# A change to a kernel

A Trainium2 kernel in Tile. Each change is traced through the code before it is run; then its result is given, and at the end why.

## The inputs

From the reference program:

~~~python
D_MODEL = 1024
BATCH = 1
SEQ = 256
DEPTH = 2
GRID_W = 64
CTX_LEN = 256
NORM_EPS = 1e-6
FFN_DIM = 4 * D_MODEL
HEAD_DIM = 64
RWKV_DIM = D_MODEL // 2
RWKV_HEADS = RWKV_DIM // HEAD_DIM
DECAY_LORA = 64
AAA_LORA = 64
GATE_LORA = 128
RWKV_COLS = 3 * RWKV_DIM + DECAY_LORA + AAA_LORA + GATE_LORA
RWKV_GN_EPS = 64e-5
DIFF_V = 2 * HEAD_DIM
DIFF_HEADS = (D_MODEL // 2) // DIFF_V
DIFF_QK = DIFF_HEADS * 2 * HEAD_DIM
DIFF_COLS = 2 * DIFF_QK + DIFF_HEADS * DIFF_V
HYB_IN = RWKV_COLS + DIFF_COLS
MIX_WIDTH = RWKV_DIM + DIFF_HEADS * DIFF_V
Q_BLOCK = 128
ROPE_BASE = 10000.0
ROPE_AXIS = HEAD_DIM // 2
D_INNER = 2 * D_MODEL
SSD_HEAD_DIM = 64
SSD_HEADS = D_INNER // SSD_HEAD_DIM
SSD_GROUPS = 8
SSD_HPG = SSD_HEADS // SSD_GROUPS
D_STATE = 128
CONV_W = 5
CONV_DIM = D_INNER + 2 * SSD_GROUPS * D_STATE
SSD_IN = D_INNER + CONV_DIM + SSD_HEADS
CHUNK = 128
N_EVEN = (DEPTH + 1) // 2
N_ODD = DEPTH // 2
_first_inputs = first_inputs
_narrow_inputs = first_inputs
def setup_inputs(seed=0):
    out = dict(first_inputs(seed))
    for name, value in second_inputs(seed + 1).items():
        if name != "x":
            out[name + "_2"] = value
    return out
def setup_inputs(seed=0):
    import zlib
    import numpy as np
    out = dict(_drawn_inputs(seed))
    spreads = {}
    factors = {'qk_gain_2': 5.211, 'cmp_pos_2': 3.993, 'sinks_2': 11.474, 'conv_b_2': 5.532}
    for name, (base, spread) in spreads.items():
        noise = np.random.default_rng([zlib.crc32(name.encode()), seed]).standard_normal(out[name].shape)
        drawn = base * np.exp(spread * noise) if base else spread * noise
        out[name] = jnp.asarray(drawn.astype(out[name].dtype))
    for name, factor in factors.items():
        out[name] = (out[name] * factor).astype(out[name].dtype)
    return out
~~~

## The kernel

This version passes the check below. Parts that the changes do not touch are left out, as marked.

~~~python
import math
import numpy as np
import concourse.bass as bass
import concourse.tile as tile
from concourse import mybir
F32 = mybir.dt.float32
I32 = mybir.dt.int32
F32R = mybir.dt.float32r
AF = mybir.ActivationFunctionType
ALU = mybir.AluOpType
AX = mybir.AxisListType
PSUM = bass.MemoryType.PSUM
MUL, ADD, SUB, MAX, MIN = ALU.mult, ALU.add, ALU.subtract, ALU.max, ALU.min
T = 256
D = 1024
KT = 8
# ... lines 17 to 94 left out
def layout(inp):
    g = {k: np.asarray(v) for k, v in inp.items()}
    A = {}
# ... lines 98 to 107 left out
    order = [np.concatenate([np.arange(6144, 6176)] * 4)]
# ... lines 109 to 120 left out
    order = [np.concatenate([fc, off['a_gate'] + ar(24)] + [fc] * 12)]
# ... lines 122 to 183 left out
    cs = consts()
# ... lines 185 to 187 left out
def weave(*streams):
    live = [[g, w, 0.0] for g, w in streams]
    while live:
        s = min(live, key=lambda s: s[2] / s[1])
        try:
            c = next(s[0])
            s[2] += c
            yield c
        except StopIteration:
            live.remove(s)
def drain(g):
    for _ in g:
        pass
class Act:
    def __init__(self, hi, lo):
        self.hi, self.lo = hi, lo
class Kern:
# ... lines 205 to 212 left out
    def tl(self, pool, shape, tag, dt=F32, **k):
        return pool.tile(shape, dt, name=self.nm(tag), tag=tag, **k)
    def pool(self, name, bufs=1, side=None, **k):
        p = self.tc.alloc_tile_pool(name=name, bufs=bufs, side=side, **k)
        return p
    def dump(self, name, ap):
        if self.dbg is not None:
            self.dbg(name, ap)
    def C(self, name):
        for i, c in enumerate(self.cc):
            if name in c:
                o, w = c[name]
                return self.cst[i][:, o:o + w]
# ... lines 226 to 229 left out
    def V(self, name, j=None):
        o, w = self.vc[name]
        return self.vec[:, o:o + w] if j is None else self.vec[:, o + j:o + j + 1]
    def PSt(self, tag='mm'):
        return self.tl(self.ps[tag], [128, 512], 'ps' + tag)
    def banks(self, **tags):
        for p in reversed(self.ps.values()):
            p.release()
        self.ps = {t: self.pool('ps' + t, bufs=n, space=PSUM) for t, n in tags.items()}
# ... lines 239 to 241 left out
        self.ps = {}
        self.banks(mm=4, w=4)
# ... lines 244 to 250 left out
        self.ones = self.tl(G, [128, 128], 'ones')
# ... lines 252 to 254 left out
        self.eps = {}
# ... lines 256 to 262 left out
        nc.scalar.activation(th, cc, AF.Tanh, scale=0.5)
# ... lines 264 to 275 left out
    def wraw(self, name, b, cols=1024, ring=None):
        raw = self.tl(ring, [128, KT, cols // KT], 'raw0', bufs=8) if ring else \
            self.tl(self.W, [128, KT, cols // KT], 'raw', bufs=4)
        src = self.A[name]
        src = src[b] if not isinstance(b, tuple) else src[b[0], b[1]]
        self.nc.sync.dma_start(raw, src.rearrange("p (k c) -> p k c", k=KT))
        return raw
    def wsplit(self, raw):
        nc = self.nc
        hi = self.tl(self.W, [128, KT, 128], 'whi', F32R, bufs=2)
        lo = self.tl(self.W, [128, KT, 128], 'wlo', F32R, bufs=2)
        n = raw.shape[1]
        nc.scalar.activation(hi[:, :n], raw, AF.Copy)
        nc.vector.tensor_tensor(lo[:, :n], raw, hi[:, :n].bitcast(F32), SUB)
        return hi, lo
    def mm3(self, ps, whi, wlo, act, n0, n1, start=True, stop=True, ks=range(KT)):
        nc = self.nc
        ks = list(ks)
        for i, k in enumerate(ks):
            nc.tensor.matmul(ps, whi[:, k], act.hi[k][:, n0:n1], start=start and i == 0, stop=False)
            nc.tensor.matmul(ps, whi[:, k], act.lo[k][:, n0:n1], start=False, stop=False)
        for i, k in enumerate(ks):
            nc.tensor.matmul(ps, wlo[:, k], act.hi[k][:, n0:n1], start=False,
                             stop=stop and i == len(ks) - 1)
    def proj(self, name, b, act, n0, n1):
        hi, lo = self.wsplit(self.wraw(name, b))
        ps = self.PSt('mm')[:, :n1 - n0]
        self.mm3(ps, hi, lo, act, n0, n1)
        return ps
    def projs(self, out, name, b, act, n0, n1):
        nc = self.nc
        whi, wlo = self.wsplit(self.wraw(name, b))
        ps = self.PSt('mm')[:, :n1 - n0]
        runs = [(w, a, k) for k in range(KT) for w, a in ((whi, act.hi), (whi, act.lo))]
        runs += [(wlo, act.hi, k) for k in range(KT)]
        for i, (w, a, k) in enumerate(runs):
            nc.tensor.matmul(ps, w[:, k], a[k][:, n0:n1], start=i == 0, stop=i == len(runs) - 1)
            if i % 6 == 5 and i < len(runs) - 1:
                yield 6 * (n1 - n0) / 2400
        out.append(ps)
        yield 6 * (n1 - n0) / 2400
    def adas(self, l, b0, b1, ring=None):
# ... lines 318 to 341 left out
    def ada(self, *a, **k):
        drain(self.adas(*a, **k))
    def stat(self, out, sq, heads=False):
        self.nc.tensor.matmul(out, sq, self.C('two' if heads else 'one'), start=True, stop=True)
    def rsq(self, ps, n, inv, eps, X):
        nc = self.nc
        q = math.sqrt(1.5)
        v, y, t = (self.tl(X, [128, 32], f'rq{c}', bufs=2)[:, :n] for c in 'vyt')
        yi = y.bitcast(I32)
        nc.vector.tensor_scalar(v, ps, inv, -0.5 * eps, op0=MUL, op1=ADD)
        nc.vector.tensor_scalar(yi, v.bitcast(I32), 1, 2, op0=ALU.logical_shift_left,
                                op1=ALU.logical_shift_right)
        nc.vector.tensor_scalar(yi, yi, -1, 0x5f3759df - 0x400000, op0=MUL, op1=ADD)
        nc.vector.tensor_tensor(t, y, y, MUL)
        nc.vector.tensor_tensor(t, t, v, MUL)
        nc.vector.scalar_tensor_tensor(y, t, 1.5, y, op0=ADD, op1=MUL)
        nc.vector.tensor_tensor(t, y, y, MUL)
        nc.vector.scalar_tensor_tensor(t, t, q, v, op0=MUL, op1=MUL)
        nc.vector.scalar_tensor_tensor(v, t, 2.5 / q, t, op0=ADD, op1=MUL)
        nc.vector.scalar_tensor_tensor(y, v, 1.875, y, op0=ADD, op1=MUL)
        return y
    def spread(self, out, y):
        self.nc.tensor.transpose(out, y.to_broadcast([128, 128]), self.C('ident'))
    def rms(self, xs, X, mid=None):
        nc = self.nc
        ns = len(xs)
        ps = self.PSt('w')[:, :2 * ns]
# ... lines 369 to 379 left out
        pr = self.PSt('w')[:, :T * ns]
# ... lines 381 to 383 left out
    def mod_act(self, l, which, streams, P, X, mid=None, late=None):
        nc = self.nc
        N = T * len(streams)
        hi = [self.tl(P, [128, N], 'hhi', F32R, bufs=KT) for _ in range(KT)]
        lo = [self.tl(P, [128, N], 'hlo', F32R, bufs=KT) for _ in range(KT)]
        xs = [(self.xl, self.xc)[j] for j in streams]
        pr = self.rms(xs, X, mid)
# ... lines 391 to 426 left out
    def split(self, hi, lo, f):
        self.nc.scalar.activation(hi, f, AF.Copy)
        self.nc.vector.tensor_tensor(lo, f, hi.bitcast(F32), SUB)
    def hybrid(self):
# ... lines 431 to 435 left out
        X = self.pool('X0')
# ... lines 437 to 442 left out
        X = self.X = self.pool('X')
# ... lines 444 to 511 left out
        self.banks(mm=2, w=2, x=1, s=1, ya=2)
# ... lines 513 to 516 left out
        drain(weave((self.rwkv_units(), 230.0), (self.diff_attention(act), 180.0)))
# ... lines 518 to 520 left out
        self.banks(mm=4, w=4)
# ... lines 522 to 527 left out
        qkv, state = [], dict(values=0, heads=0)
# ... lines 529 to 542 left out
        dense = projections()
# ... lines 544 to 556 left out
        ps = self.PSt('w')[:, :2]
        nc.tensor.matmul(ps, self.ones, t, start=True, stop=True)
# ... lines 559 to 567 left out
        nc, P = self.nc, self.DF
        ident = self.C('ident')
# ... lines 570 to 625 left out
        sq = self.tl(P, [128, 512], 'e', bufs=1)
        nc.scalar.activation(sq, o, AF.Square)
        yield 0.6
        ps = self.PSt('w')[:, :4]
# ... lines 630 to 633 left out
        pr = self.PSt('w')
# ... lines 635 to 684 left out
    def unit_steps(self, hf, tt):
        nc, U = self.nc, self.U
        ident = self.C('ident')
        H = [slice(0, 64), slice(64, 128)]
# ... lines 689 to 692 left out
        for s in range(8):
# ... lines 694 to 703 left out
            if S is not None:
                for q, j, d in QS:
                    nc.tensor.matmul(px[H[d], j], ar[:, q, 0], S[:, q], start=False, stop=True,
                                     skip_group_check=True)
# ... lines 708 to 716 left out
            if s < 7:
                pS = self.PSt('s')[:, :256].rearrange("p (q c) -> p q c", q=4)
                if S is not None:
                    for h in range(2):
                        nc.tensor.matmul(pS[H[h]], ident[H[h], H[h]], S[H[h], :, H[h]], start=True, stop=False,
                                         skip_group_check=True)
# ... lines 723 to 728 left out
                pc = self.pcol[:, 2 * hf:2 * hf + 2, :, s].rearrange("p j d -> p (j d)")
# ... lines 730 to 733 left out
            py = self.PSt('ya')[:, :256].rearrange("p (q c) -> p q c", q=4)
# ... lines 735 to 742 left out
            for d in range(2):
                c = (s % 4) if d == 0 else 3 - s % 4
                o = self.y[hf][:, :, 256 * (s // 4) + 64 * c:256 * (s // 4) + 64 * c + 64]
                src = py.rearrange("p (j d) c -> p j d c", d=2)[:, :, d]
                if d:
                    src = src[:, :, ::-1]
# ... lines 749 to 756 left out
    def inverse(self, tt):
# ... lines 758 to 794 left out
        for half in range(2):
            ms = slice(16 * half, 16 * half + 16)
            pt = self.PSt('ya').rearrange("p (m t) -> p m t", m=16)
# ... lines 798 to 804 left out
    def rwkv_prep(self, p, k, r, v, yk, wdad, wt, wup, aup, ha0, hka, oka, hrk, Q, X):
        nc = self.nc
        hf, j = p // 2, p % 2
        ident = self.C('ident')
# ... lines 809 to 825 left out
        ps = self.PSt('w')
# ... lines 827 to 851 left out
        ps = self.PSt('w')
        nc.tensor.matmul(ps, self.C('blk64'), t1, start=True, stop=True)
        nc.vector.tensor_tensor(self.bonus[p], ps, v, MUL)
        for d in range(2):
# ... lines 856 to 860 left out
            nc.scalar.activation(w.rearrange("p a b -> p (a b)"), pw, AF.Tanh, scale=0.5)
            nc.vector.tensor_scalar(w, w, 1.0, None, op0=ADD)
            for s in range(2):
                pg = self.PSt('w').rearrange("p (t k c) -> p t k c", t=2, k=2)
                for dt in range(2):
                    nc.tensor.matmul(pg[:, dt], w[:, 2 * s + (dt if d == 0 else 1 - dt)],
                                     self.C(f'tri{d}'), start=True, stop=True)
                eP = self.tl(X, [128, 2, 2, 128], 'eP', bufs=2)
                eN = self.tl(X, [128, 2, 128], 'eN', bufs=2)
                nc.scalar.activation(eP, pg, AF.Exp, scale=-0.5 * DEC)
                nc.scalar.activation(eN, pg[:, :, 0], AF.Exp, scale=0.5 * DEC)
# ... lines 872 to 875 left out
                def src(t):
# ... lines 877 to 882 left out
                nc.vector.tensor_tensor(out(ar, 0), src(kk), ev(eP[:, :, 1]), MUL)
                nc.vector.tensor_tensor(out(ar, 1), src(r), ev(eP[:, :, 0]), MUL)
                nc.vector.scalar_tensor_tensor(out(bk, d), src(b2s[d]), 0.5, ev(eN), op0=MUL, op1=MUL)
                nc.vector.tensor_tensor(out(bk, 1 - d), src(kms[d]), ev(eN), MUL)
                ps = self.PSt('w').rearrange("p (s c) -> p s c", s=4)
                for c in range(4):
                    nc.tensor.transpose(ps[:, c], bk[:, c].rearrange("p k t -> p (k t)"), ident)
                bt = self.tl(X, [128, 4, 128], 'bt', bufs=2)
                nc.scalar.activation(bt, ps, AF.Copy)
                cs = slice(4 * s, 4 * s + 4)
                nc.gpsimd.dma_start(self.bkd[hf][:, j, d, cs], bk.rearrange("p s k c -> p s (k c)"))
                nc.gpsimd.dma_start(self.ard[hf][:, j, d, cs], ar)
                nc.gpsimd.dma_start(self.btd[hf][:, j, d, cs], bt)
    def group_norm(self, hf):
        nc, X = self.nc, self.R
        ident = self.C('ident')
        y = self.y[hf]
        st = self.PSt('w')[:, :16]
        for j in range(2):
            pm = self.PSt('w')
            nc.tensor.matmul(pm, self.blkm, y[:, j], start=True, stop=True)
            nc.vector.tensor_tensor(y[:, j], y[:, j], pm, SUB)
            yield 1.0
        for j in range(2):
            sq = self.tl(X, [128, 512], 'gsq', bufs=1)
            nc.scalar.activation(sq, y[:, j], AF.Square)
            for t in range(4):
                self.stat(st[:, 8 * j + 2 * t:8 * j + 2 * t + 2], sq[:, 128 * t:128 * t + 128], heads=True)
            yield 1.0
        r = self.rsq(st, 16, 1.0 / 64, 64e-5, X)
        yield 2.0
        for j in range(2):
            p = 2 * hf + j
            yx = self.tl(X, [128, 4, 2, 64], 'gsq', bufs=1)
            nc.vector.tensor_copy(yx, r[:, 8 * j:8 * j + 8].rearrange("p (t h) -> p t h", h=2)[:, :, :, None]
                                  .to_broadcast([128, 4, 2, 64]))
            pr = self.PSt('w')
            for t in range(4):
                nc.tensor.transpose(pr[:, 128 * t:128 * t + 128], yx[:, t].rearrange("p h c -> p (h c)"), ident)
            nc.vector.tensor_tensor(y[:, j], y[:, j], pr, MUL)
            nc.vector.tensor_scalar(y[:, j], y[:, j], self.V('ln_w', p), self.V('ln_b', p), op0=MUL, op1=ADD)
# ... lines 924 to 927 left out
            self.dump(f'ao{p}', y[:, j])
            yield 2.0
    def hyb_out(self):
# ... lines 931 to 934 left out
        Z = self.pool('Z')
        hi = [self.tl(Z, [128, 512], 'zhi', F32R, bufs=8) for _ in range(8)]
        lo = [self.tl(Z, [128, 512], 'zlo', F32R, bufs=8) for _ in range(8)]
        for h in range(4):
            self.split(hi[4 + h], lo[4 + h], self.o[h])
        for j in range(2):
            self.split(hi[j], lo[j], self.y[0][:, j])
        drain(self.group_norm(1))
        for j in range(2):
            self.split(hi[2 + j], lo[2 + j], self.y[1][:, j])
        order = [4, 5, 6, 7, 0, 1, 2, 3]
        act = Act(hi, lo)
        for b in range(8):
            whi, wlo = self.wsplit(self.wraw('hyout', b))
            ps = self.PSt('mm')
            self.mm3(ps, whi, wlo, act, 0, 512, ks=order)
            self.residual(b, ps, 0, 2, [(1, 0), (0, T)])
        self.dump('xl1', self.xl[0])
        self.dump('xc1', self.xc[1])
        Z.release()
    def residual(self, b, ps, l, m, parts):
        for j, c in parts:
            x = self.xk((self.xl, self.xc)[j], b)
            self.nc.vector.scalar_tensor_tensor(x, ps[:, c:c + T], self.mod[l][:, 8 * m + b, j:j + 1], x,
                                                op0=MUL, op1=ADD)
    def mlp(self, l, streams):
        nc = self.nc
        N = T * len(streams)
        P = self.pool('mlp')
        X = self.pool('X1')
# ... lines 965 to 967 left out
        parts = [(j, T * i) for i, j in enumerate(streams)]
        for fb in range(4):
            hi = [self.tl(Hp, [128, N], 'hi', F32R, bufs=12) for _ in range(8)]
            lo = [self.tl(Hp, [128, N], 'lo', F32R, bufs=12) for _ in range(8)]
            for i in range(8):
                ps = self.proj(f'w1{l}', 8 * fb + i, act, 0, N)
                r = self.tl(Hp, [128, N], 'r', bufs=2)
                nc.scalar.activation(r, ps, AF.Relu)
                f = self.tl(Hp, [128, N], 'f', bufs=2)
                nc.vector.tensor_tensor(f, r, r, MUL)
                self.split(hi[i], lo[i], f)
            h = Act(hi, lo)
            for b in range(8):
                ps = self.proj(f'w2{l}', (fb, b), h, 0, N)
                self.residual(b, ps, l, 5, parts)
        Hp.release()
        P.release()
        self.dump(f'xl_mlp{l}', self.xl[0])
    def softplus(self, x, P):
        nc = self.nc
        sh = list(x.shape)
        u = self.tl(P, sh, 'spu')
        s = self.tl(P, sh, 'sps')
        q = self.tl(P, sh, 'spq')
        nc.scalar.activation(u, x, AF.Abs)
        nc.scalar.activation(u, u, AF.Exp, scale=-1.0)
        nc.vector.tensor_scalar(s, u, 2.0, None, op0=ADD)
        nc.vector.reciprocal(s, s)
        nc.vector.tensor_tensor(s, s, u, MUL)
        nc.vector.tensor_tensor(q, s, s, MUL)
        nc.vector.tensor_scalar(u, q, 1.0 / 17, None, op0=MUL)
        for k in range(7, 0, -1):
            nc.vector.scalar_tensor_tensor(u, u, 1.0 / (2 * k + 1), q, op0=ADD, op1=MUL)
        nc.vector.scalar_tensor_tensor(u, u, 1.0, s, op0=ADD, op1=MUL)
        nc.vector.tensor_scalar(x, x, 0.0, None, op0=MAX)
        nc.vector.scalar_tensor_tensor(x, u, 2.0, x, op0=MUL, op1=ADD)
    def ssd(self):
        nc = self.nc
        ident = self.C('ident')
        Hs = self.pool('S1h', side='right')
        X = self.pool('X1')
        act = self.mod_act(1, 0, [1, 0], Hs, X)
        X.release()
        self.XC.release()
        Z = self.pool('Z1')
        P = self.pool('S1')
        self.load_consts(2, P)
        yhi = [self.tl(Z, [128, T], 'yhi', F32R, bufs=16) for _ in range(16)]
        ylo = [self.tl(Z, [128, T], 'ylo', F32R, bufs=16) for _ in range(16)]
        cw = self.tl(P, [128, 32, 5], 'cw')
# ... lines 1018 to 1192 stand in the diff
        pr = self.rms([self.xl], X)
        for k in range(KT):
            x = self.xk(self.xl, k)
            nc.vector.scalar_tensor_tensor(x, x, self.V('nfg', k), pr, op0=MUL, op1=MUL)
        X.release()
        self.dump('x2', self.xl[0])
    def norm_act(self, gain, P, X):
        nc = self.nc
        hi = [self.tl(P, [128, T], 'hhi', F32R, bufs=KT) for _ in range(KT)]
        lo = [self.tl(P, [128, T], 'hlo', F32R, bufs=KT) for _ in range(KT)]
        pr = self.rms([self.xl], X)
        todo = []
        for k in range(KT):
            f = self.tl(X, [128, T], 'mf', bufs=4)
            nc.vector.scalar_tensor_tensor(f, self.xk(self.xl, k), self.V(gain, k), pr, op0=MUL, op1=MUL)
            nc.scalar.activation(hi[k], f, AF.Copy)
            todo.append((lo[k], f, 0.0, hi[k]))
            if len(todo) > 1:
                self.low(*todo.pop(0))
        for t in todo:
            self.low(*t)
        return Act(hi, lo)
    def gelu(self, u, P, tag):
        nc = self.nc
        t = self.tl(P, list(u.shape), tag, bufs=2)
        nc.scalar.activation(t, u, AF.Square)
        nc.vector.tensor_scalar(t, t, 0.044715, 1.0, op0=MUL, op1=ADD)
        nc.vector.tensor_tensor(t, t, u, MUL)
        nc.scalar.activation(t, t, AF.Tanh, scale=math.sqrt(2.0 / math.pi))
        nc.vector.scalar_tensor_tensor(t, t, 1.0, u, op0=ADD, op1=MUL)
        return t
    def block2(self):
        nc, A = self.nc, self.A
        ident = self.C('ident')
        H = [slice(0, 64), slice(64, 128)]
        Hb = self.pool('B2h', side='right')
        P = self.pool('B2')
        X = self.pool('X3')
# ... lines 1231 to 1233 left out
        Y = self.pool('B2a')
        blkm = self.tl(P, [128, 128], 'blkm')
        nc.vector.tensor_scalar(blkm, self.C('blk64'), 1.0 / 64, None, op0=MUL)
        g8 = self.tl(P, [128, 6], 'g8')
        nc.vector.tensor_scalar(g8, self.V('qkg'), 0.125, None, op0=MUL)
# ... lines 1239 to 1245 left out
        for i, n in enumerate(('oha', 'ohb')):
            ps = self.PSt('w')[:8, :384]
            nc.tensor.matmul(ps, tab[:, 8 * i:8 * i + 8], self.C(n)[:33], start=True, stop=True)
            f = self.tl(P, [8, 384], f'f{i}')
            nc.scalar.activation(f, ps, AF.Copy)
            nc.gpsimd.dma_start(fd[8 * i:8 * i + 8], f[:, None, :].to_broadcast([8, 128, 384]))
# ... lines 1252 to 1260 left out
        def pj():
            ps = self.proj('win2', blk[0], act, 0, T)
            blk[0] += 1
            return ps
        ps = pj()
        gl = self.tl(Y, [32, T], 'gl')
        nc.scalar.activation(gl, ps[:32], AF.Tanh, scale=0.5)
        nc.vector.tensor_scalar(gl, gl, 0.5, 0.5, op0=MUL, op1=ADD)
        gT = self.tl(P, [128, 2, 32], 'gT')
        pt = self.PSt('w')[:, :64].rearrange("p (a b) -> p a b", a=2)
        for i in range(2):
            nc.tensor.transpose(pt[:, i], gl[:, 128 * i:128 * i + 128], ident[0:32, 0:32])
        nc.vector.tensor_copy(gT, pt)
        nfb = self.tl(Y, [64, 1], 'nfb')
        nc.vector.tensor_scalar(nfb, self.V('fb')[:64], -1.0, None, op0=MUL)
        lf = self.tl(Y, [64, T], 'lf')
        nc.scalar.activation(lf, ps[:64], AF.Identity, scale=-1.0, bias=nfb)
        self.softplus(lf, Y)
        one = self.tl(Y, [64, T], 'one')
        nc.vector.memset(one, 1.0)
        cf = self.tl(Y, [64, T], 'cf')
        nc.vector.tensor_tensor_scan(cf, one, lf, 0.0, MUL, SUB)
# ... lines 1283 to 1288 left out
        o8 = self.C('oh8')
        nc.vector.tensor_copy(fr[0:8], o8[0:8, :, None].to_broadcast([8, 8, T]))
        nc.vector.tensor_tensor(fr[32:40], cf[32:40, None, :].to_broadcast([8, 8, T]),
                                o8[32:40, :, None].to_broadcast([8, 8, T]), MUL)
        kw = []
        for kv in range(2):
            w = self.tl(Y, [128, 16, 32], f'kw{kv}')
            nc.gpsimd.memset(w, 0.0)
            nc.vector.tensor_copy(w[:, :, 30:31], self.V('cpos')[:, 16 * kv:16 * kv + 16, None])
            for g in range(2):
                ps = pj()
                for par in range(2):
                    src = bass.AP(tensor=ps.tensor, offset=ps[H[par], par:par + 1].offset,
                                  ap=[ps[H[par]].ap[0], [2, 16], [16, 15]])
                    nc.vector.tensor_copy(w[H[par], :, 15 * g:15 * g + 15], src)
            kw.append(w)
        ph = self.PSt('w')[:, :256]
        for kv in range(2):
            for b in range(4):
                raw = self.wraw('cw1', (kv, b)).rearrange("p a b -> p (a b)").rearrange("p (k c) -> p k c", k=4)
                for i in range(4):
                    l = 4 * b + i
                    g = 2 * kv + l % 2
                    nc.tensor.matmul(ph[32 * g:32 * g + 32], kw[kv][:, l], raw[:, i], start=l < 2, stop=l >= 14)
        hs = self.tl(Y, [128, 256], 'hs')
        nc.scalar.activation(hs, ph, AF.Copy)
        pt = self.PSt('w')[:, :256].rearrange("p (c k r n) -> p c k r n", c=2, k=2, r=2)
        for c in range(2):
            nc.tensor.transpose(pt[:, c].rearrange("p k r n -> p (k r n)"), hs[:, 128 * c:128 * c + 128], ident)
        hT = self.tl(Y, [128, 2, 2, 32], 'hT')
        nc.vector.tensor_reduce(hT, pt.rearrange("p c k r n -> p c k n r"), AX.X, ADD)
        hp = self.tl(Y, [128, 2, 2, 32], 'hp')
        nc.vector.tensor_tensor(hp, hT, hT[:, :, :, 30:31].to_broadcast([128, 2, 2, 32]), ADD)
# ... lines 1322 to 1331 left out
        def qknorm(ps, gain, out, n):
            sq = self.tl(Y, [128, T], 'qsq', bufs=2)[:, :n]
            nc.scalar.activation(sq, ps, AF.Square)
            pm = self.PSt('w')[:, :n]
            nc.tensor.matmul(pm, blkm, sq, start=True, stop=True)
            nc.scalar.activation(sq, pm, AF.Ln, bias=self.eps[1e-6])
            nc.scalar.activation(sq, sq, AF.Exp, scale=-0.5)
            nc.vector.scalar_tensor_tensor(out, ps, gain, sq, op0=MUL, op1=MUL)
        kcmp = self.tl(P, [128, 16], 'kcmp')
        qknorm(pk, self.V('qkg', 1), kcmp, 16)
# ... lines 1342 to 1347 left out
        nc.scalar.activation(vcmp[:15], pv[:15], AF.Copy)
        Y.release()
        Y = self.pool('B2y')
        def tokens(ps, tag):
            x = self.tl(Y, [128, T], 'vx', bufs=2)
            nc.scalar.activation(x, ps, AF.Copy)
            pt = self.PSt('w')[:, :T]
            for i in range(2):
                nc.tensor.transpose(pt[:, 128 * i:128 * i + 128], x[:, 128 * i:128 * i + 128], ident)
# ... lines 1357 to 1368 left out
        def probs(q, k, r, bias, sink_h=None, gate=None, extra=None):
# ... lines 1370 to 1396 left out
            pt = self.PSt('w')[:, :384]
# ... lines 1398 to 1405 left out
        pc = [None, None]
        for g in range(2):
# ... lines 1408 to 1427 left out
            for i, (a, b) in enumerate(((0, 7), (8, 23))):
                pt = self.PSt('w').rearrange("p (c q) -> p c q", c=4)
# ... lines 1430 to 1434 left out
        def finish(br, c, po):
            hi = self.tl(P, [128, T], f'ohi{br}{c}', F32R)
            lo = self.tl(P, [128, T], f'olo{br}{c}', F32R)
# ... lines 1438 to 1442 left out
        for c in range(4):
            po = self.PSt('mm')[:, :T]
            for g in range(2):
                h = 4 * g + c
                nc.tensor.matmul(po[H[g], :128], vcmp[:7, g], pc[g][:7, 0, c], start=True, stop=False,
                                 skip_group_check=True)
                nc.tensor.matmul(po[H[g], 128:], vcmp[:15, g], pc[g][:15, 1, c], start=False, stop=False,
                                 skip_group_check=True)
# ... lines 1451 to 1459 left out
        for c in range(4):
            po = self.PSt('mm')[:, :T]
# ... lines 1462 to 1469 left out
        for c in range(4):
            po = self.PSt('mm')[:, :T]
# ... lines 1472 to 1476 left out
        Y = self.pool('B2z')
        hi = [self.tl(Y, [128, T], f'chi{b}', F32R) for b in range(8)]
        lo = [self.tl(Y, [128, T], f'clo{b}', F32R) for b in range(8)]
        for b2 in range(4):
            accs = [self.tl(Y, [128, T], f'acc{i}', bufs=2) for i in range(2)]
            for br in range(3):
                whi, wlo = self.wsplit(self.wraw('wbr2', (br, b2)))
# ... lines 1484 to 1513 left out
    def ffn2(self):
        nc = self.nc
        P = self.pool('F2')
        X = self.pool('X4')
        act = self.norm_act('nffn', P, X)
        X.release()
        Y = self.pool('F2y')
        hi = [self.tl(P, [128, T], f'fhi{i}', F32R) for i in range(22)]
        lo = [self.tl(P, [128, T], f'flo{i}', F32R) for i in range(22)]
        cw = self.V('cw2v').rearrange("p (a b) -> p a b", a=22)
        for i in range(22):
            ps = self.proj('wg2', i, act, 0, T)
            pp = self.tl(Y, [128, T + 2], 'pp', bufs=2)
# ... lines 1527 to 1536 left out
        for b in range(8):
            ps = self.PSt('mm')[:, :T]
            for f in range(3):
                n = 8 if f < 2 else 6
                raw = self.wraw('wd2', (f, b)) if f < 2 else self.wraw6('wd2b', b)
                whi, wlo = self.wsplit(raw)
# ... lines 1543 to 1549 left out
    def wraw6(self, name, b):
        raw = self.tl(self.W, [128, KT, 128], 'raw', bufs=4)[:, :6]
# ... lines 1552 to 1583 left out
~~~

## The check

Each version is built for the chip and then run in the instruction-level simulator with its race detector on. The run must end, and the outputs must be finite and agree with the reference within bounds. A version can fail by a data race, a semaphore race, a deadlock, NaN or inf, wrong values, a read of memory that it has not written, or a refusal by the build. The simulator fills memory that was never written with NaN and refuses most reads of bytes that still belong to an earlier tile. Tile gives a tile its slot at its first write; tiles of one tag take their slots in the order in which the code first writes them, while other ready work may be reordered; a deadlock over slots is found when the kernel is built.

## Change 1, to the kernel above

~~~diff
--- before.py
+++ after.py
@@ -1018,175 +1018,216 @@
         cb = self.tl(P, [128, 32], 'cb')
         nc.vector.tensor_scalar(cw.rearrange("p a b -> p (a b)"), self.V('cw'), 0.5, None, op0=MUL)
         nc.vector.tensor_scalar(cb, self.V('cb'), 0.5, None, op0=MUL)
-        m256 = self.tl(P, [128, 128], 'm256')
-        nc.vector.memset(m256, 1.0 / 256)
+        self.banks(mm=4, w=3, y=1)
         D = self.pool('S2')
         ps = self.proj('ssdin', 0, act, 0, 512)
-        dt = self.tl(D, [64, 512], 'dt')
-        nc.scalar.activation(dt, ps[:64], AF.Identity, bias=self.V('dtb')[:64])
-        self.softplus(dt, D)
+        raw = self.tl(D, [64, 512], 'raw')
+        nc.scalar.activation(raw, ps[:64], AF.Identity, bias=self.V('dtb')[:64])
         an = self.tl(D, [64, 1], 'an')
         nc.scalar.activation(an, self.V('alog')[:64], AF.Exp)
-        nc.vector.tensor_scalar(an, an, -1.0, None, op0=MUL)
-        dA = self.tl(D, [64, 512], 'dA')
-        nc.vector.tensor_scalar(dA, dt, an, None, op0=MUL)
-        rst = self.tl(D, [64, 512], 'rst')
-        nc.vector.memset(rst, 1.0)
-        nc.vector.memset(rst[0:32, 0:512:128], 0.0)
-        nc.vector.memset(rst[32:64, 127:512:128], 0.0)
-        cs = self.tl(D, [64, 512], 'cs')
-        nc.vector.tensor_tensor_scan(cs[0:32], rst[0:32], dA[0:32], 0.0, MUL, ADD)
-        nc.vector.tensor_tensor_scan(cs[32:64, ::-1], rst[32:64, ::-1], dA[32:64, ::-1], 0.0, MUL, ADD)
-        self.dump('dt', dt)
-        self.dump('cs', cs)
-        lc = self.tl(D, [64, 4], 'lc')
-        nc.vector.tensor_copy(lc[0:32], cs[0:32, 127:512:128])
-        nc.vector.tensor_copy(lc[32:64], cs[32:64, 0:512:128])
-        dtT = self.tl(P, [128, 4, 64], 'dtT')
-        csT = self.tl(P, [128, 4, 64], 'csT')
-        lst = self.tl(P, [128, 4, 64], 'lst')
-        dec = self.tl(P, [128, 4, 64], 'dec')
-        for src, dst in ((dt, dtT), (cs, csT), (lc, lst)):
-            pt = self.PSt('w')[:, :256].rearrange("p (a b) -> p a b", a=4)
-            for i in range(4):
-                x = src[:, 128 * i:128 * i + 128] if src is not lc else \
-                    lc[:, i:i + 1].to_broadcast([64, 128])
-                nc.tensor.transpose(pt[:, i], x, ident[0:64, 0:64])
-            nc.vector.tensor_copy(dst, pt)
-        nc.vector.tensor_tensor(dec, lst, csT, SUB)
+        t4 = lambda tag: self.tl(P, [128, 4, 64], tag)
+        dtT, ncs, csT, lst, dec = t4('dtT'), t4('ncs'), t4('csT'), t4('lst'), t4('dec')
+        pt = self.PSt('w')
+        p4 = pt[:, :256].rearrange("p (a b) -> p a b", a=4)
+        for i in range(4):
+            nc.tensor.transpose(p4[:, i], raw[:, 128 * i:128 * i + 128], ident[0:64, 0:64])
+        nc.tensor.transpose(pt[:, 256:320], an.to_broadcast([64, 128]), ident[0:64, 0:64])
+        nc.vector.tensor_copy(dtT, p4)
+        self.softplus(dtT, D)
+        dA = self.tl(D, [128, 4, 64], 'dA')
+        nc.vector.scalar_tensor_tensor(dA, dtT, -1.0, pt[:, None, 256:320].to_broadcast([128, 4, 64]),
+                                       op0=MUL, op1=MUL)
+        pc = self.PSt('w')[:, :256].rearrange("p (a b) -> p a b", a=4)
+        pl = self.PSt('w')[:, :256]
+        for i in range(4):
+            for d in range(2):
+                nc.tensor.matmul(pc[:, i, 32 * d:32 * d + 32], self.C('mb' if d else 'mf'),
+                                 dA[:, i, 32 * d:32 * d + 32], start=True, stop=True)
+        nc.tensor.matmul(pl, self.ones, dA.rearrange("p a b -> p (a b)"), start=True, stop=True)
+        nc.vector.tensor_copy(csT, pc)
+        nc.vector.tensor_scalar(ncs, csT, -1.0, None, op0=MUL)
+        self.dump('dtT', dtT)
+        self.dump('csT', csT)
+        nc.vector.tensor_tensor(dec, pl.rearrange("p (a b) -> p a b", a=4), csT, SUB)
         nc.scalar.activation(dec, dec, AF.Exp)
         nc.vector.tensor_tensor(dec, dec, dtT, MUL)
-        nc.scalar.activation(lst, lst, AF.Exp)
+        nc.scalar.activation(lst, pl.rearrange("p (a b) -> p a b", a=4), AF.Exp)
         D.release()
         Cp = self.pool('S3')
-        zeros = lambda t, n: nc.gpsimd.memset(t, 0.0)
+        ready, state = [], dict(done=0)
+        outs = []
         def conv(b, j, s0, out):
             ns = 2 - s0
-            N = T * ns
-            ps = self.proj('ssdin', b, act, T * s0, 512)
+            po = []
+            yield from self.projs(po, 'ssdin', b, act, T * s0, 512)
             pp = self.tl(Cp, [128, 2, 260], 'pp', bufs=2)[:, :ns]
             nc.gpsimd.memset(pp[:, :, 0:2], 0.0)
             nc.gpsimd.memset(pp[:, :, 258:260], 0.0)
-            nc.scalar.activation(pp[:, :, 2:258], ps.rearrange("p (s t) -> p s t", s=ns), AF.Copy)
+            nc.scalar.activation(pp[:, :, 2:258], po[0].rearrange("p (s t) -> p s t", s=ns), AF.Copy)
             u = self.tl(Cp, [128, 2, T], 'cu', bufs=2)[:, :ns]
-            nc.vector.tensor_scalar(u, pp[:, :, 0:T], cw[:, j, 0:1], cb[:, j:j + 1], op0=MUL, op1=ADD)
+            nc.scalar.activation(u, pp[:, :, 0:T], AF.Identity, scale=cw[:, j, 0:1], bias=cb[:, j:j + 1])
             for k in range(1, 5):
                 nc.vector.scalar_tensor_tensor(u, pp[:, :, k:k + T], cw[:, j, k:k + 1], u, op0=MUL, op1=ADD)
             t = self.tl(Cp, [128, 2, T], 'ct', bufs=2)[:, :ns]
             nc.scalar.activation(t, u, AF.Tanh)
             nc.vector.scalar_tensor_tensor(out.rearrange("p (s t) -> p s t", s=ns), t, 1.0, u, op0=ADD, op1=MUL)
-        for g in range(8):
-            b0 = 1 + 6 * g
-            xs = [self.tl(Cp, [128, 512], f'xs{i}', bufs=2) for i in range(2)]
-            Bf = self.tl(Cp, [128, 512], 'Bf', bufs=2)
-            Cf = self.tl(Cp, [128, T], 'Cf', bufs=2)
-            for i in range(2):
-                conv(b0 + i, 2 * g + i, 0, xs[i])
-            conv(b0 + 2, 16 + g, 0, Bf)
-            conv(b0 + 3, 24 + g, 1, Cf)
-            zs = []
-            for i in range(2):
-                ps = self.proj('ssdin', b0 + 4 + i, act, T, 512)
-                t = self.tl(Cp, [128, T], 'zt', bufs=2)
-                nc.scalar.activation(t, ps, AF.Tanh, scale=0.5)
-                z = self.tl(Cp, [128, T], 'zs', bufs=4)
-                nc.vector.scalar_tensor_tensor(z, t, 1.0, ps, op0=ADD, op1=MUL)
-                zs.append(z)
-            Bt = self.tl(Cp, [128, 4, 128], 'Bt', bufs=2)
-            xt = self.tl(Cp, [128, 4, 256], 'xt', bufs=2)
-            pt = self.PSt('w')
-            for i in range(4):
-                nc.tensor.transpose(pt[:, 128 * i:128 * i + 128], Bf[:, 128 * i:128 * i + 128], ident)
-            nc.scalar.activation(Bt.rearrange("p a b -> p (a b)"), pt, AF.Copy)
-            for i in range(2):
-                pt = self.PSt('w')
-                for j in range(4):
-                    nc.tensor.transpose(pt[:, 128 * j:128 * j + 128], xs[i][:, 128 * j:128 * j + 128], ident)
-                nc.scalar.activation(xt[:, :, 128 * i:128 * i + 128], pt.rearrange("p (a b) -> p a b", a=4),
-                                     AF.Copy)
-            cbm = [self.tl(Cp, [128, 2, 128], f'cbm{d}', bufs=2) for d in range(2)]
-            pc = self.PSt('w')[:, :256].rearrange("p (a b) -> p a b", a=2)
-            for i in range(2):
-                nc.tensor.matmul(pc[:, i], Bf[:, T + 128 * i:T + 128 * i + 128], Cf[:, 128 * i:128 * i + 128],
-                                 start=True, stop=True)
-            for d in range(2):
-                nc.vector.tensor_tensor(cbm[d], pc, self.C('mf' if d == 0 else 'mb')[:, None, :]
-                                        .to_broadcast([128, 2, 128]), MUL)
-            py = [self.PSt('w')[:, :T] for _ in range(2)]
-            r4 = lambda t, i, d: t[:, i, 32 * d + 4 * g:32 * d + 4 * g + 4]
-            x4 = lambda i: xt[:, i].rearrange("p (h c) -> p h c", h=4)
-            for d in range(2):
-                order = [0, 1, 2, 3] if d == 0 else [1, 0, 3, 2]
-                h = None
-                for n, i in enumerate(order):
-                    if n >= 2:
-                        c = i - 2
-                        pb = self.PSt('w').rearrange("p (h l) -> p h l", h=4)
-                        for q in range(4):
-                            nc.tensor.transpose(pb[:, q], csT[:, i, 32 * d + 4 * g + q:32 * d + 4 * g + q + 1]
-                                                .to_broadcast([128, 128]), ident)
-                        ce = self.tl(Cp, [128, 4, 128], 'ce', bufs=2)
-                        nc.scalar.activation(ce, pb, AF.Exp)
-                        nc.vector.tensor_tensor(ce, ce, Cf[:, None, 128 * c:128 * c + 128]
-                                                .to_broadcast([128, 4, 128]), MUL)
-                        csb = r4(csT, i, d)[:, :, None].to_broadcast([128, 4, 128])
-                        gt = self.tl(Cp, [128, 4, 128], 'gt', bufs=2)
-                        nc.vector.tensor_tensor(gt, pb, csb, MIN)
-                        nc.vector.tensor_tensor(gt, gt, csb, SUB)
-                        nc.scalar.activation(gt, gt, AF.Exp)
-                        nc.vector.tensor_tensor(gt, gt, cbm[d][:, c:c + 1, :].to_broadcast([128, 4, 128]), MUL)
-                        xd = self.tl(Cp, [128, 4, 64], 'xd', bufs=2)
-                        nc.vector.tensor_tensor(xd, x4(i), r4(dtT, i, d)[:, :, None].to_broadcast([128, 4, 64]),
-                                                MUL)
-                        for q in range(4):
-                            o = py[q // 2][64 * (q % 2):64 * (q % 2) + 64, 128 * c:128 * c + 128]
-                            nc.tensor.matmul(o, xd[:, q], gt[:, q], start=d == 0 and n == 2, stop=False,
-                                             skip_group_check=True)
-                            nc.tensor.matmul(o, h[:, q], ce[:, q], start=False, stop=d == 1 and n == 3,
-                                             skip_group_check=True)
-                    if n < 3:
-                        xw = self.tl(Cp, [128, 4, 64], 'xw', bufs=2)
-                        nc.vector.tensor_tensor(xw, x4(i), r4(dec, i, d)[:, :, None].to_broadcast([128, 4, 64]),
-                                                MUL)
-                        ph = self.PSt('w')[:, :256]
-                        nc.tensor.matmul(ph, Bt[:, i], xw.rearrange("p h c -> p (h c)"), start=True, stop=True)
-                        hn = self.tl(Cp, [128, 4, 64], 'h', bufs=4)
-                        if h is None:
-                            nc.scalar.activation(hn.rearrange("p h c -> p (h c)"), ph, AF.Copy)
-                        else:
-                            nc.vector.tensor_tensor(hn, h, r4(lst, i, d)[:, :, None].to_broadcast([128, 4, 64]),
-                                                    MUL)
-                            nc.vector.tensor_tensor(hn, hn, ph.rearrange("p (h c) -> p h c", h=4), ADD)
-                        h = hn
-            pm = self.PSt('w')[:, :T]
-            yg = []
-            for i in range(2):
-                y = self.tl(Cp, [128, T], 'yg', bufs=4)
-                nc.vector.scalar_tensor_tensor(y, xs[i][:, T:], self.V('ssdd', 2 * g + i), py[i], op0=MUL, op1=ADD)
-                nc.vector.scalar_tensor_tensor(y, zs[i], 0.5, y, op0=MUL, op1=MUL)
-                sq = self.tl(Cp, [128, T], 'ysq', bufs=2)
-                nc.scalar.activation(sq, y, AF.Square)
-                nc.tensor.matmul(pm, m256, sq, start=i == 0, stop=i == 1)
-                yg.append(y)
-            rs = self.tl(Cp, [128, T], 'rs', bufs=2)
-            nc.scalar.activation(rs, pm, AF.Ln, bias=self.eps[1e-6])
-            nc.scalar.activation(rs, rs, AF.Exp, scale=-0.5)
-            for i in range(2):
-                nc.vector.scalar_tensor_tensor(yg[i], yg[i], self.V('ssdg', 2 * g + i), rs, op0=MUL, op1=MUL)
-                self.dump(f'yn{2 * g + i}', yg[i])
-                self.split(yhi[2 * g + i], ylo[2 * g + i], yg[i])
+        def dense():
+            for g in range(8):
+                while state['done'] < g - 1:
+                    yield next(inner)
+                b0 = 1 + 6 * g
+                xs = [self.tl(Cp, [128, 512], f'xs{i}', bufs=2) for i in range(2)]
+                Bf = self.tl(Cp, [128, 512], 'Bf', bufs=2)
+                Cf = self.tl(Cp, [128, T], 'Cf', bufs=2)
+                for i in range(2):
+                    yield from conv(b0 + i, 2 * g + i, 0, xs[i])
+                yield from conv(b0 + 2, 16 + g, 0, Bf)
+                yield from conv(b0 + 3, 24 + g, 1, Cf)
+                zs = []
+                for i in range(2):
+                    po = []
+                    yield from self.projs(po, 'ssdin', b0 + 4 + i, act, T, 512)
+                    t = self.tl(Cp, [128, T], 'zt', bufs=2)
+                    nc.scalar.activation(t, po[0], AF.Tanh, scale=0.5)
+                    z = self.tl(Cp, [128, T], 'zs', bufs=4)
+                    nc.vector.scalar_tensor_tensor(z, t, 1.0, po[0], op0=ADD, op1=MUL)
+                    zs.append(z)
+                ready.append((xs, Bf, Cf, zs))
+            lo4 = Act(yhi[:8], ylo[:8])
+            for b in range(8):
+                while state['done'] < 4:
+                    yield next(inner)
+                if b % 2 == 0:
+                    bank = self.PSt('mm')
+                ps = bank[:, T * (b % 2):T * (b % 2) + T]
+                yield from self.out_rows(ps, 'ssdout', (0, b), lo4, b % 2 == 0, False)
+                outs.append(ps)
+        def groups():
+            hold = []
+            for g in range(8):
+                while len(ready) <= g:
+                    yield next(mains)
+                yield from self.ssd_group(g, ready[g], (csT, ncs, dtT, dec, lst), Cp, hold)
+                if g % 2:
+                    yield from self.ssd_norm(hold, Cp, yhi, ylo)
+                    hold = []
+                state['done'] += 1
+        inner, mains = groups(), dense()
+        drain(weave((mains, 236.0), (inner, 150.0)))
+        hi4 = Act(yhi[8:], ylo[8:])
+        for b in range(8):
+            drain(self.out_rows(outs[b], 'ssdout', (1, b), hi4, False, True))
+            self.residual(b, outs[b], 1, 2, [(0, 0)])
         Cp.release()
         P.release()
         Hs.release()
-        for b in range(8):
-            ps = self.PSt('mm')[:, :T]
-            for f in range(2):
-                hi, lo = self.wsplit(self.wraw('ssdout', (f, b)))
-                self.mm3(ps, hi, lo, Act(yhi[8 * f:8 * f + 8], ylo[8 * f:8 * f + 8]), 0, T, start=f == 0,
-                         stop=f == 1)
-            self.residual(b, ps, 1, 2, [(0, 0)])
         Z.release()
+        self.banks(mm=4, w=4)
         self.dump('xl_ssd', self.xl[0])
+    def out_rows(self, ps, name, b, act, start, stop):
+        nc = self.nc
+        whi, wlo = self.wsplit(self.wraw(name, b))
+        runs = [(w, a, k) for k in range(KT) for w, a in ((whi, act.hi), (whi, act.lo), (wlo, act.hi))]
+        for i, (w, a, k) in enumerate(runs):
+            nc.tensor.matmul(ps, w[:, k], a[k], start=start and i == 0, stop=stop and i == len(runs) - 1,
+                             skip_group_check=True)
+            if i % 12 == 11:
+                yield 1.3
+    def ssd_group(self, g, tiles, steps, Cp, hold):
+        nc = self.nc
+        ident = self.C('ident')
+        csT, ncs, dtT, dec, lst = steps
+        xs, Bf, Cf, zs = tiles
+        Bt = self.tl(Cp, [128, 4, 128], 'Bt', bufs=2)
+        xt = self.tl(Cp, [128, 4, 256], 'xt', bufs=2)
+        for i, x in enumerate((*xs, Bf)):
+            pt = self.PSt('w').rearrange("p (a b) -> p a b", a=4)
+            for j in range(4):
+                nc.tensor.transpose(pt[:, j], x[:, 128 * j:128 * j + 128], ident)
+            nc.scalar.activation(Bt if i == 2 else xt[:, :, 128 * i:128 * i + 128], pt, AF.Copy)
+            yield 0.4
+        cbm = [self.tl(Cp, [128, 2, 128], f'cbm{d}', bufs=2) for d in range(2)]
+        pc = self.PSt('w')[:, :256].rearrange("p (a b) -> p a b", a=2)
+        for i in range(2):
+            nc.tensor.matmul(pc[:, i], Bf[:, T + 128 * i:T + 128 * i + 128], Cf[:, 128 * i:128 * i + 128],
+                             start=True, stop=True)
+        for d in range(2):
+            nc.vector.tensor_tensor(cbm[d], pc, self.C('mf' if d == 0 else 'mb')[:, None, :]
+                                    .to_broadcast([128, 2, 128]), MUL)
+        yield 0.6
+        py = self.PSt('y').rearrange("p (a c) -> p a c", a=2)
+        col = lambda q, d: 32 * d + 4 * g + q
+        r4 = lambda t, i, d: t[:, i, 32 * d + 4 * g:32 * d + 4 * g + 4, None].to_broadcast([128, 4, 64])
+        x4 = lambda i: xt[:, i].rearrange("p (h c) -> p h c", h=4)
+        for d in range(2):
+            h = None
+            for n, i in enumerate([0, 1, 2, 3] if d == 0 else [1, 0, 3, 2]):
+                if n < 3:
+                    xw = self.tl(Cp, [128, 4, 64], 'xw', bufs=2)
+                    nc.vector.tensor_tensor(xw, x4(i), r4(dec, i, d), MUL)
+                if n >= 2:
+                    c = i - 2
+                    pb = self.PSt('w').rearrange("p (h l) -> p h l", h=4)
+                    for q in range(4):
+                        nc.tensor.transpose(pb[:, q], csT[:, i, col(q, d):col(q, d) + 1].to_broadcast([128, 128]),
+                                            ident)
+                    gt = self.tl(Cp, [128, 4, 128], 'gt', bufs=2)
+                    for q in range(4):
+                        nc.scalar.activation(gt[:, q], pb[:, q], AF.Exp, bias=ncs[:, i, col(q, d):col(q, d) + 1])
+                    ce = self.tl(Cp, [128, 4, 128], 'ce', bufs=2)
+                    nc.scalar.activation(ce, pb, AF.Exp)
+                    xd = self.tl(Cp, [128, 4, 64], 'xd', bufs=2)
+                    nc.vector.tensor_tensor(xd, x4(i), r4(dtT, i, d), MUL)
+                    nc.vector.scalar_tensor_tensor(gt, gt, 3e38, cbm[d][:, c:c + 1].to_broadcast([128, 4, 128]),
+                                                   op0=MIN, op1=MUL)
+                    nc.vector.tensor_tensor(ce, ce, Cf[:, None, 128 * c:128 * c + 128]
+                                            .to_broadcast([128, 4, 128]), MUL)
+                    yield 3.0
+                    for q in range(4):
+                        o = py[64 * (q % 2):64 * (q % 2) + 64, q // 2, 128 * c:128 * c + 128]
+                        nc.tensor.matmul(o, xd[:, q], gt[:, q], start=d == 0 and n == 2 and q < 2, stop=False,
+                                         skip_group_check=True)
+                        nc.tensor.matmul(o, h[:, q], ce[:, q], start=False, stop=d == 1 and n == 3,
+                                         skip_group_check=True)
+                if n < 3:
+                    ph = self.PSt('w')[:, :256]
+                    nc.tensor.matmul(ph, Bt[:, i], xw.rearrange("p h c -> p (h c)"), start=True, stop=True)
+                    hn = self.tl(Cp, [128, 4, 64], 'h', bufs=4)
+                    if h is None:
+                        nc.scalar.activation(hn.rearrange("p h c -> p (h c)"), ph, AF.Copy)
+                    else:
+                        nc.vector.tensor_tensor(hn, h, r4(lst, i, d), MUL)
+                        nc.vector.tensor_tensor(hn, hn, ph.rearrange("p (h c) -> p h c", h=4), ADD)
+                    h = hn
+                    yield 1.2
+        for i in range(2):
+            y = self.tl(Cp, [128, T], 'yg', bufs=6)
+            nc.vector.scalar_tensor_tensor(y, xs[i][:, T:], self.V('ssdd', 2 * g + i), py[:, i], op0=MUL, op1=ADD)
+            nc.vector.scalar_tensor_tensor(y, zs[i], 0.5, y, op0=MUL, op1=MUL)
+            hold.append((g, i, y))
+        yield 0.6
+    def ssd_norm(self, hold, Cp, yhi, ylo):
+        nc = self.nc
+        ps = self.PSt('w')[:, :4]
+        for n, (g, i, y) in enumerate(hold):
+            sq = self.tl(Cp, [128, T], 'ysq', bufs=2)
+            nc.scalar.activation(sq, y, AF.Square)
+            for t in range(2):
+                c = 2 * (n // 2) + t
+                nc.tensor.matmul(ps[:, c:c + 1], sq[:, 128 * t:128 * t + 128], self.C('one'),
+                                 start=n + t == 0, stop=i == 1, skip_group_check=True)
+            yield 0.4
+        r = self.rsq(ps, 4, 1.0 / 256, 1e-6, Cp)
+        yield 2.0
+        pr = self.PSt('w')
+        for c in range(4):
+            self.spread(pr[:, 128 * c:128 * c + 128], r[:, c:c + 1])
+        for n, (g, i, y) in enumerate(hold):
+            p = pr[:, T * (n // 2):T * (n // 2) + T]
+            nc.vector.scalar_tensor_tensor(y, y, self.V('ssdg', 2 * g + i), p, op0=MUL, op1=MUL)
+            self.dump(f'yn{2 * g + i}', y)
+            self.split(yhi[2 * g + i], ylo[2 * g + i], y)
+        yield 1.0
     def final_norm(self):
         nc = self.nc
         X = self.pool('X2')
~~~

### Trace

1. The hunks, in order.
- `m256` goes; `banks(mm=4, w=3, y=1)` comes in, 8 banks.
- The dt path is transposed first; `pt`, `pc`, `pl` come from tag 'w'; the scans become matmuls with `C('mf')`, `C('mb')`, `self.ones`; `ncs` is new.
- `conv` becomes a generator on `projs`; the first tap moves to ScalarE.
- `dense()` and `groups()` are generators that call `next` on each other and are drained by `weave`.
- The output projection is split: half 0 at the end of `dense`, two `ps` per 'mm' bank; half 1 afterwards.
- `ssd_group`: `py` is one bank of tag 'y'; `gt` uses Exp with bias and MIN 3e38; `yg` has bufs=6.
- `ssd_norm`: column sums by matmul, `rsq`, `spread`.

2. Prologue slots and values. `pt`, `pc`, `pl` fill the 3 slots of 'w', and each is read out before `ssd_group` allocates. `dA = (dtT * -1) * exp(alog)` takes one PSUM input, columns 256:320, written by the transpose of `an`. The 8 matmuls into `pc` each set start and stop. The Trainium skill, PSUM — Partial Sum Buffer, says a first matmul clears the bank's bits and leaves the data, so earlier columns survive. `cbm` is indexed [source, target] and masked by `mf` for d=0, so `mf.T @ dA` is the inclusive forward prefix sum. `pl` holds chunk totals on all partitions, which is the old `lst`. `csT`, `ncs`, `dec`, `lst` are each written before their first read.

3. Can a generator be resumed while it runs? `mains` calls `next(inner)` while `done < g - 1`; `inner` calls `next(mains)` while `len(ready) <= g`. With `mains` in its wait for group g, `len(ready) = g` and `done <= g - 2`. `inner` then works on group `done`, and on finishing it starts `done + 1 <= g - 1 < len(ready)` without waiting. With `inner` in its wait for g, `done = g`, `mains` is at group g and `g < g - 1` is false. After the append, `mains` moves to g+1 and `g < g` is false. After g=7 it meets `done < 4` with `done = 7`, also false. If `mains` enters that loop itself, `len(ready) = 8`. No re-entry occurs.

4. StopIteration inside a generator? `next(mains)` is called only while `ready` is short, and `mains` yields in `out_rows` after the last append. `next(inner)` is called only with `done <= 5`, so `inner` has work left. Neither is exhausted there.

5. Slots of `xs`, `Bf`, `Cf` (bufs=2) and `zs` (bufs=4). Dense group g starts only once `done >= g - 1`, so all readers of group g-2 are already in program order before it. g=2 waits for group 0, g=7 for group 5. `xs` is read last in `ssd_group`'s tail, before `done += 1`. At most two groups are live, which is 2 slots and 4 `zs`.

6. 'mm' slots. In the conv phase `projs` holds one tile across yields, and the inner stream never allocates 'mm'. The tail of `dense` takes banks at b=0,2,4,6: 4 tiles in 4 slots, held until `residual`. All conv tiles are read earlier, and nothing else asks for 'mm' until `banks(mm=4, w=4)`. `whi`/`wlo` (bufs=2) are used only by the main stream.

7. Accumulation in shared 'mm' banks. b=0 starts, clearing the bank's bits, and sums 24 matmuls in columns 0:256. b=1 has `start=False`, finds columns 256:512 clear, overwrites and then adds. The second half adds with no start onto set bits. No other matmul touches these banks. `yhi[:8]` belongs to groups 0..3 and is written by `ssd_norm` at g=1 and g=3, before `done` reaches 4. `residual(b, ...)` reads half a bank that b+1 writes next; both lie in one tile, which Tile serialises by bank.

8. `py` bits. At d=0, n=2, c=0: q=0 starts on partitions 0:64, q=1 on 64:128, clearing separate quadrants. q=2,3 write columns 256:384 with clear bits and overwrite. n=3 writes c=1, columns 128:256 and 384:512, again clear. d=1 (i=3, then 2) adds onto set bits. All 512 columns are written before the read `py[:, i]`. One 'y' slot serves groups in sequence.

9. Inner 'w' slots. In `ssd_group` each of `pt`, `pc`, `pb`, `ph` is read out before the next allocation. `ssd_norm` holds `ps`, then `pr`. Peak use stays within 3. `yg` has 4 live in 6 slots, `h` at most 2 in 4.

10. `ssd_norm` sums. n=0,t=0 starts column 0; n=0,t=1 overwrites column 1; n=1 adds to both; n=2,3 do the same in columns 2,3. The output is [128,1], so `C('one')` must be one column. `stat` uses it as its default operand, `rms`'s `ps` has width `2 * ns`, one column per 128 tokens, and `two` fills two columns, which agrees. `rsq` forms `v = ps * inv - 0.5 * eps` and needs a negative v, so the constant carries -0.5; its definition is left out, and `group_norm` calls `rsq` with the same positive 1/n convention. `spread` puts column c at tokens 128c, matching `T * (n // 2)`.

11. The new exponent. Before, `gt = exp(min(pb, csb) - csb)` never had a positive argument. Now the argument is `cs[target] - cs[source]` over the full 128×128 block. On the masked side it is positive, up to the sum of `dt * exp(alog)` over 127 tokens. fp32 Exp overflows above about 88.7, which needs a mean step of 0.7. The draws of `alog` and `dtb` are left out. A head with decay 16 and dt 0.05 already reaches 100, so inf in `gt` is plausible.

12. Does such an inf reach an output? The next access to `gt` is `op0=MIN` with 3e38, then `op1=MUL` with `cbm`. Masked entries of `cbm` are finite times 0, so the result is 3e38 × 0 = 0, not inf × 0. Unmasked entries have arguments at or below 0. The Trainium skill, ScalarE: Activation LUTs, says out-of-range inputs are clamped and does not yield NaN for a finite argument. The inf lives only between the activation's write and the MIN, and the check as stated asks for finite outputs. Whether the simulator stops on a transient inf in SBUF, the Trainium skill does not say.

13. Legality and space. The activation with pointer scale and bias reads SBUF `cw`, `cb`. GpSimd touches only `pp` in SBUF. No vector op has two PSUM inputs. SBUF growth is about 1 KiB for `ncs`, 2 KiB for `yg` and under 1 KiB for `rq*`, less `m256` and `rs` (2.5 KiB). Pools release in the order Cp, P, Hs, Z as before.

14. Weighing. No slot cycle, unordered access or unwritten read was found, and the start flags hold in all three shared banks. The riskiest new access is the Exp into `gt`, which can hold inf briefly; the line `scalar_tensor_tensor(gt, gt, 3e38, cbm..., op0=MIN, op1=MUL)` closes it for the outputs. The remaining risk is a stop on that transient inf, which would be E. The forecast is a pass.

Verdict before the run: it passes the check (chance of passing: 57 in 100).

### Result

The version produced NaN or inf.

~~~text
NonfiniteError: dt.float32@psw1741_9082_set:[[512, 128], [1, 128]]_acted has 7551 nonfinite elements, 46.087646484375%
~~~

## Trying a fix

Step 11 found the overflow, and steps 12 and 14 the stop on its inf. The region `[[512, 128], [1, 128]]` of a `psw` tile is one `pb[:, q]`; `acted` fits its Exp. 7551 of 16384 elements, 46.09%, stays below the 8128 masked. The bound must precede Exp.

~~~diff
--- before.py
+++ after.py
@@ -1173,6 +1173,8 @@
                                             ident)
                     gt = self.tl(Cp, [128, 4, 128], 'gt', bufs=2)
+                    csb = csT[:, i, col(0, d):col(0, d) + 4, None].to_broadcast([128, 4, 128])
+                    nc.vector.tensor_tensor(gt, pb, csb, MIN)
                     for q in range(4):
-                        nc.scalar.activation(gt[:, q], pb[:, q], AF.Exp, bias=ncs[:, i, col(q, d):col(q, d) + 1])
+                        nc.scalar.activation(gt[:, q], gt[:, q], AF.Exp, bias=ncs[:, i, col(q, d):col(q, d) + 1])
                     ce = self.tl(Cp, [128, 4, 128], 'ce', bufs=2)
                     nc.scalar.activation(ce, pb, AF.Exp)
~~~

`min(pb, csb)` plus the bias `ncs` is at most 0, so every Exp result is at most 1; unmasked arguments keep their values apart from rounding above 0. `ce`, `dec` and `lst` already take exponents at or below about 0. The patch adds no tile and one PSUM operand beside an SBUF one, a form the passing kernel used. The remaining risk is a second fault hidden in the new normalisation or the accumulation across shared banks. Chance of passing: 85 in 100.

The patched version passed the check.

The run confirms that bounding the exponent before Exp removes the stop and that no further fault shows in the simulator; the patched version was not run on a chip. The patch cures the fault. It gives up part of the change: VectorE works on `pb` again before ScalarE's Exp, though the bias `ncs` stays. `op0=MIN` with 3e38 is now redundant and could become a plain multiply by `cbm`.

## Why change 1 failed

The rule comes from the message: the simulator stops when an activation's own result is nonfinite, so the later `op0=MIN` is never reached. Before the change, `tensor_tensor(gt, pb, csb, MIN)` and `SUB` kept the argument at or below 0.

On a chip (not run) likely only the checker objects: MIN turns the overflow into 3e38 and the zero mask removes it.

The trace in hindsight. Step 11 reached the right line and called inf in `gt` "plausible". Step 12 dismissed it: "The inf lives only between the activation's write and the MIN, and the check as stated asks for finite outputs." That leans on outputs alone, although the failure list names "NaN or inf" without limiting it to the outputs. Step 14 then ranked it as a remaining risk and still forecast a pass.

The diff showed the guard moving: MIN and SUB stood before Exp, and afterwards MIN stood behind it, with 3e38 a constant needed only if overflow occurs.

Smaller notes follow. Step 11's "already reaches 100" holds: 16 × 0.05 × 127 = 101.6. Step 12's "does not yield NaN for a finite argument" is its own inference from the clamping. Step 13 omitted that `dt`, `rst`, `cs` and `lc` leave pool `S2` while `raw` and the reshaped `dA` enter, harmless here.

To carry over. When a change moves a clamp from before an Exp to after it, bound the Exp's argument over the whole block, masked entries included. If it passes about 88.7 in fp32 for the data run, the simulator stops at the activation itself, whatever cleans the value later.
